# A change to a kernel

A Trainium2 kernel in raw Bass. Each change is traced through the code before it is run; then its result is given, and at the end why.

## The inputs

From the reference program:

~~~python
D_MODEL = 1024
BATCH = 1
SEQ = 256
DEPTH = 2
NORM_EPS = 1e-6
GLA_HEADS = 4
GLA_DV = D_MODEL // 8
GLA_DK = GLA_DV // 2
GLA_LOWRANK = 16
GLA_TAU = 16.0
GLA_CHUNK = 64
NSA_HEADS = 8
NSA_KV_GROUPS = 2
NSA_HEAD_DIM = D_MODEL // 16
CMP_BLOCK = 32
CMP_STRIDE = 16
CMP_HIDDEN = 4 * NSA_HEAD_DIM
SEL_BLOCK = 64
N_SELECT = 8
WINDOW = 512
Q_BLOCK = 128
D_INNER = 2 * D_MODEL
SSM_HEAD_DIM = 64
SSM_HEADS = D_INNER // SSM_HEAD_DIM
SSM_GROUPS = 4
SSM_STATE = 128
CONV_K = 4
SSM_CHUNK = 64
CONV_CH = D_INNER + 2 * SSM_GROUPS * SSM_STATE
FFN_DENSE = ((8 * D_MODEL // 3 + 127) // 128) * 128
N_EXPERTS = 8
TOP_K = 2
FFN_EXPERT = 7 * D_MODEL // 2
N_EVEN = (DEPTH + 1) // 2
N_ODD = DEPTH // 2
HYB_SPLITS = (GLA_HEADS * GLA_DK, GLA_HEADS * GLA_DK, GLA_HEADS * GLA_DV, GLA_LOWRANK, GLA_HEADS * GLA_DV,
              NSA_HEADS * NSA_HEAD_DIM, 6 * NSA_KV_GROUPS * NSA_HEAD_DIM, 3 * NSA_HEADS)
HYB_IN = sum(HYB_SPLITS)
SSM_SPLITS = (D_INNER, CONV_CH, SSM_HEADS)
def setup_inputs(seed=0):
    out = dict(first_inputs(seed))
    for name, value in second_inputs(seed + 1).items():
        if name != "x":
            out[name + "_2"] = value
    return out
def setup_inputs(seed=0):
    import zlib
    import numpy as np
    out = dict(_drawn_inputs(seed))
    spreads = {}
    factors = {'gla_gk_bias': 5.297,
     'nsa_cmp_pe': 4.675,
     'ssm_conv_b': 4.262,
     'ssm_d': 2.986,
     'pre_norm_gain_2': 2.835,
     'post_norm_gain_2': 3.711,
     'b_ada_2': 2.973}
    for name, (base, spread) in spreads.items():
        noise = np.random.default_rng([zlib.crc32(name.encode()), seed]).standard_normal(out[name].shape)
        drawn = base * np.exp(spread * noise) if base else spread * noise
        out[name] = __import__('jax').numpy.asarray(drawn.astype(out[name].dtype))
    for name, factor in factors.items():
        out[name] = (out[name] * factor).astype(out[name].dtype)
    return out
~~~

## The kernel

This version passes the check below. Parts that the changes do not touch are left out, as marked.

~~~python
import math
import numpy as np
import concourse.bass as bass
from concourse import mybir
from contextlib import ExitStack
F32 = mybir.dt.float32
F32R = mybir.dt.float32r
I32 = mybir.dt.int32
ALU = mybir.AluOpType
ACT = mybir.ActivationFunctionType
AX = mybir.AxisListType
D = 1024
T = 256
NT = 2
KD = 8
# ... lines 16 to 19 left out
HALF = 2048
# ... lines 21 to 31 left out
def const_layout():
# ... lines 33 to 37 left out
    at, out = 0, {}
# ... lines 39 to 42 left out
def param_layout():
# ... lines 44 to 46 left out
    at, out = 0, {}
# ... lines 48 to 53 left out
class Program:
# ... lines 55 to 70 left out
    def leave_branch(self):
        self.fence()
# ... lines 73 to 76 left out
    def put(self, name, build, waits, signal=True):
# ... lines 78 to 95 left out
    def fence(self):
        marks = [(self.sem[n], self.count[n]) for n in self.NAMES[:4]]
        for n in self.NAMES[:4]:
            self.queue[n].append((flat(marks), None, None))
        return marks
# ... lines 101 to 104 left out
    def emit_engine(self, block, name):
        def walk(eng, steps):
            seen = {}
            for waits, build, update in steps:
# ... lines 109 to 112 left out
                if update == "branch":
                    flag, inner = build
                    value = eng.value_load(flag, min_val=0, max_val=2 * T)
                    with eng.If(value > 0):
                        walk(eng, inner)
                elif build is not None:
                    ins = build(eng)
                    if update is not None:
                        ins.then_inc(*update)
        {"tensor": block.tensor, "vector": block.vector, "scalar": block.scalar,
         "gpsimd": block.gpsimd, "sync": block.sync}[name](lambda eng: walk(eng, self.queue[name]))
def flat(waits):
    out = []
    for w in waits:
        if w is None:
            continue
        if isinstance(w, list):
            out += flat(w)
        else:
            out.append(w)
    return out
class Slots:
# ... lines 135 to 143 stand in the diff
        self.last[i] = list(tokens)
class Ring:
    def __init__(self, P, slots, order):
        self.P, self.slots, self.order = P, slots, order
        self.asked, self.ready = [], {}
        if order is not None:
            self.chan = [P.channel(f"s_w{i}") for i in range(len(slots))]
            for n in range(len(slots)):
                self.load(n, None)
    def load(self, n, after):
        if self.order is None or n >= len(self.order):
            return
        i = n % len(self.slots)
        src, width = self.order[n]
        self.ready[n] = self.P.dma("sync", self.chan[i], self.slots[i][:, 0:width], src, after)
    def next(self, src, width=HALF):
        n = len(self.asked)
        self.asked.append((src, width))
        return n, self.slots[n % len(self.slots)], self.ready.get(n)
    def done(self, n, *tokens):
        self.load(n + len(self.slots), list(tokens))
class Split:
    def __init__(self, P, ring, high, low, order):
        self.P, self.ring, self.high, self.low, self.order = P, ring, high, low, order
        self.asked, self.ready, self.free = [], {}, [None] * len(high)
        self.made, self.raw, self.first = 0, None, []
# ... lines 170 to 175 stand in the diff
    def make(self, src, width, part):
        P, i = self.P, self.made % len(self.high)
        w = width // 2
        if part == 0:
            self.raw = self.ring.next(src, width)
            self.first = []
        n, raw, loaded = self.raw
        hi, lo, raw = self.high[i][:, 0:w], self.low[i][:, 0:w], raw[:, part * w:part * w + w]
        a = P.act(lambda e: e.activation(hi, raw, ACT.Copy), loaded, self.free[i])
        b = P.dve(lambda e: e.tensor_tensor(lo, raw, hi, ALU.subtract), a, self.free[i])
        self.first += [a, b]
        if part == 1:
            self.ring.done(n, *self.first)
        self.ready[self.made] = [a, b]
        self.made += 1
    def next(self, src, width, part):
        m = len(self.asked)
        self.asked.append((src, width, part))
        if self.order is None:
            self.make(src, width, part)
        elif m == 0:
            for k in range(len(self.high)):
                self.make(*self.order[k])
        i = m % len(self.high)
        return m, (self.high[i][:, 0:width // 2], self.low[i][:, 0:width // 2]), self.ready[m]
    def done(self, m, *tokens):
        self.free[m % len(self.high)] = list(tokens)
        if self.order is not None and m + len(self.high) < len(self.order):
# ... lines 204 to 206 left out
        while self.later and self.later[0][0] <= 0:
            self.later.pop(0)[1]()
class Reload:
    def __init__(self, P, slots):
        self.P, self.slots, self.n = P, slots, 0
        self.chan = [P.channel(f"s_r{i}") for i in range(len(slots))]
        self.free = [None for _ in slots]
    def next(self, src, width=HALF):
        i = self.n % len(self.slots)
        self.n += 1
        return i, self.slots[i], self.P.dma("sync", self.chan[i], self.slots[i][:, 0:width], src, self.free[i])
    def done(self, i, *tokens):
        self.free[i] = list(tokens)
def pipeline(n, stages, lag):
    for i in range(n + lag * (len(stages) - 1)):
        for s, stage in enumerate(stages):
# ... lines 223 to 227 left out
def build_model(nc, d, out, ctx):
    CL, CW = const_layout()
# ... lines 230 to 236 left out
    hH = sb("hH", [128, KD, T], F32R)
    hL = sb("hL", [128, KD, T], F32R)
    rH = sb("rH", [128, HALF], F32R)
    rL = sb("rL", [128, HALF], F32R)
    sw = [sb(n, [128, 8, w], F32R) for n, w in (("dtH", 32), ("dtL", 32), ("roH", 8), ("roL", 8))]
# ... lines 242 to 249 left out
    arena = sb("arena", [128, ARENA])
# ... lines 251 to 255 left out
    def schedule(pairs, order):
        P = Program(nc, ctx, sems)
# ... lines 258 to 260 left out
        def V(name):
            a, w = PL[name]
            return par[:, a:a + w]
        ident, triu, ones = C("ident"), C("triu"), C("ones")
# ... lines 265 to 269 left out
            def get(self, *shape):
                n = int(np.prod(shape))
                assert self.at + n <= ARENA, (self.at, n)
                ap = arena[:, self.at:self.at + n]
                self.at += n
                if len(shape) == 2:
                    ap = ap.rearrange("p (a b) -> p a b", b=shape[1])
                elif len(shape) == 3:
                    ap = ap.rearrange("p (a b c) -> p a b c", b=shape[1], c=shape[2])
                return ap
        AR = Arena()
        head = P.dma("sync", P.channel("s_head"), par[:, :], d["par"])
        ring = Ring(P, ring_mem, order)
        split = Split(P, ring, split_hi, split_lo, pairs)
        first = P.channel("s_first")
        for dst, src in ((X[:, :, :], d["x"].rearrange("(t p) n -> p t n", p=128)), (cst[:, :], d["cst"]), (small[:, :], d["small"]),
                         (postok[:, :], d["pos"]), (d_dtw[:, :, :], d["dtw"])):
# ... lines 287 to 293 left out
        rows32 = small[:, 512:608].rearrange("p (a n) -> p a n", a=3)
        PB = Slots(banks)
        class Hold:
# ... lines 297 to 301 left out
            def back(self):
                PB.bufs = PB.bufs + self.bufs
                PB.last = PB.last + self.last
        def copy_on(which, out_, in_, *waits):
            if which == 0:
                return P.dve(lambda e: e.tensor_copy(out_, in_), *waits)
            return P.act(lambda e: e.activation(out_, in_, ACT.Copy), *waits)
        def tt(out_, a, b, op, *waits):
            return P.dve(lambda e: e.tensor_tensor(out_, a, b, op), *waits)
        def stt(out_, a, s, b, op0, op1, *waits):
            return P.dve(lambda e: e.scalar_tensor_tensor(out=out_, in0=a, scalar=s, in1=b, op0=op0, op1=op1), *waits)
        def ts(out_, a, s1, s2, op0, op1, *waits):
            if op1 is None:
                return P.dve(lambda e: e.tensor_scalar(out_, a, s1, None, op0), *waits)
            return P.dve(lambda e: e.tensor_scalar(out_, a, s1, s2, op0, op1), *waits)
        def recip(out_, a, *waits):
            return P.dve(lambda e: e.reciprocal(out_, a), *waits)
        def actf(out_, in_, f, *waits, bias=0.0, scale=1.0, accum=None):
            if accum is None:
                return P.act(lambda e: e.activation(out_, in_, f, bias=bias, scale=scale), *waits)
            return P.act(lambda e: e.activation(out_, in_, f, bias=bias, scale=scale, accum_out=accum), *waits)
        def mm(out_, a, b, start, stop, *waits, signal=False):
            return P.pe(lambda e: e.matmul(out_, a, b, start=start, stop=stop, skip_group_check=True),
                        *waits, signal=signal)
        def tr(out_, in_, n, *waits):
            return P.pe(lambda e: e.transpose(out_, in_, ident[0:n, 0:n]), *waits)
        def rsqrt(y, v, t0, *waits):
            a = actf(t0, v, ACT.Ln, *waits)
# ... lines 330 to 384 left out
        left = list(background)
        def bg(n=2):
            for _ in range(n):
                if left:
                    left.pop(0)()
# ... lines 390 to 392 left out
        def need_gate(i):
            while i not in gate_tok:
                bg(1)
# ... lines 396 to 399 left out
        t_sw = []
        for full, hi, lo in ((d_dtw[:, :, :], sw[0], sw[1]),
                             (small[:, 608:672].rearrange("p (k n) -> p k n", k=8), sw[2], sw[3])):
            hi, lo = hi[:, :, :], lo[:, :, :]
            a = actf(hi, full, ACT.Copy)
            t_sw += [a, tt(lo, full, hi, ALU.subtract, a)]
        def row_bc(dst, cols, n, *waits):
            toks = []
            for c in range(0, n, 4):
                m = min(4, n - c)
                bi, bank, free = PB.take()
                for j in range(m):
                    tok = mm(bank[:, j * 128:(j + 1) * 128], cols[:, c + j:c + j + 1].broadcast_to([128, 128]), ident, True, True,
                             free, *waits, signal=(j == m - 1))
                toks.append(copy_on(1, dst[:, c * 128:(c + m) * 128], bank[:, 0:m * 128], tok))
                PB.give(bi, toks[-1])
            return toks
        def norm_mod(i):
# ... lines 418 to 420 left out
            toks = [actf(xn[:, t, :], X[:, t, :], ACT.Square, accum=ss[:, t:t + 1]) for t in range(NT)]
            b = ts(v, ss, 1.0 / D, EPS, ALU.mult, ALU.add, toks)
            b = rsqrt(y, v, t0, b)
            fulls = Slots([AR.get(4, 128) for _ in range(2)])
            done = []
            for t in range(NT):
                x1 = ts(xn[:, t, :], X[:, t, :], y[:, t:t + 1], None, ALU.mult, None, b)
                for h in range(2):
                    bi, bank, free = PB.take()
                    for j in range(4):
                        k = 4 * h + j
                        p = tr(bank[:, j * 128:(j + 1) * 128], xn[:, t, k * 128:(k + 1) * 128], 128, x1, free)
                    fi, full, ffree = fulls.take()
                    ends = []
                    for j in range(4):
                        k = 4 * h + j
                        o_, i_ = full[:, j, :], bank[:, j * 128:(j + 1) * 128]
                        a_, s_ = mods[:, i, 8 + k:9 + k], mods[:, i, k:k + 1]
                        if h == 1:
                            ends.append(ts(o_, i_, a_, s_, ALU.mult, ALU.add, p, ffree))
                        else:
                            ends.append(actf(o_, i_, ACT.Identity, p, ffree, bias=s_, scale=a_))
                    cols = slice(t * 128, (t + 1) * 128)
                    hi, lo = hH[:, 4 * h:4 * h + 4, cols], hL[:, 4 * h:4 * h + 4, cols]
                    c1 = actf(hi, full, ACT.Copy, ends)
                    c2 = tt(lo, full, hi, ALU.subtract, c1)
                    fulls.give(fi, c1, c2)
                    PB.give(bi, *ends)
                    done += [c1, c2]
            return done
        def start_phase():
            P.fence()
            AR.reset()
        def mm3(out_, a, b, start, stop, *waits, signal=False):
            mm(out_, a[0], b[0], start, False, *waits)
            mm(out_, a[0], b[1], False, False)
            return mm(out_, a[1], b[0], False, stop, signal=signal)
# ... lines 458 to 464 stand in the diff
                for o_, t, c, width, first in outs:
                    for kk in range(2):
                        k = 2 * quarter + kk
                        wp = [x_[:, kk, c:c + width] for x_ in wv]
                        if t is None:
                            hp = [x_[:, k, :] for x_ in (hH, hL)]
                            tok = mm3(o_, wp, hp, k == 0 and first, k == 7, ready, *waits, signal=(kk == 1))
                        else:
                            hp = [x_[:, k, t * 128:(t + 1) * 128] for x_ in (hH, hL)]
                            tok = mm3(o_, hp, wp, k == 0 and first, k == 7, ready, *waits, signal=(kk == 1))
                split.done(m, tok)
            return tok
        def silu_(dst, src, tmp, *waits):
            return actf(dst, src, ACT.Silu, *waits)
        def turn(src, dst, n, *waits, scale=None):
            ends = []
            for k in range(0, n, 2):
                bi, bank, free = PB.take()
                for j in range(2):
                    for t in range(NT):
                        p = tr(bank[:, j * 256 + t * 128:j * 256 + (t + 1) * 128],
                               src[:, t, (k + j) * 128:(k + j + 1) * 128], 128, free, *waits)
                i_ = bank[:, :].rearrange("p (a b) -> p a b", a=2)
                if isinstance(dst, tuple):
                    hi, lo = (v_[:, k:k + 2, :] for v_ in dst)
                    t1 = actf(hi, i_, ACT.Copy, p)
                    tok = tt(lo, i_, hi, ALU.subtract, t1)
                elif scale is None:
                    tok = copy_on((k // 2) % 2, dst[:, k:k + 2, :], i_, p)
                else:
                    tok = ts(dst[:, k:k + 2, :], i_, scale, None, ALU.mult, None, p)
                PB.give(bi, tok)
                ends.append(tok)
            return ends
        rT = tuple(v_[:, :].rearrange("p (k n) -> p k n", k=8) for v_ in (rH, rL))
        def out_proj(pieces, tiles, src, *waits):
            H = Hold(4)
            for k in range(tiles):
                it, part = k // 2, k % 2
                half = src[it // 2, :, HALF * (it % 2):HALF * (it % 2) + HALF]
                m, w, ready = split.next(half, HALF, part)
                for t in range(NT):
                    for c in range(2):
                        tok = mm3(H.bufs[2 * t + c][:, :], [v_[:, k % 8, t * 128:(t + 1) * 128] for v_ in pieces[k // 8]],
                                  [x_[:, c * 512:(c + 1) * 512] for x_ in w], k == 0, k == tiles - 1, ready,
                                  H.last[2 * t + c], *waits, signal=(t == 1 and c == 1))
                split.done(m, tok)
            return H, tok
        def add_gated(i, H, tok, tmp):
            gate_bc = AR.get(D)
            gt = row_bc(gate_bc, mods[:, i, 16:24], 8, need_gate(i))
            for t in range(NT):
                for c in range(2):
                    s = slice(c * 512, (c + 1) * 512)
                    a = tt(tmp[:, 2 * t + c, :], H.bufs[2 * t + c][:, :], gate_bc[:, s], ALU.mult, tok, gt)
                    tt(X[:, t, s], X[:, t, s], tmp[:, 2 * t + c, :], ALU.add, a)
                    H.last[2 * t + c] = [a]
            H.back()
        def attend(branches, pairs, finish):
            pbuf = Slots([AR.get(2, 256) for _ in range(4)])
            tbuf = Slots([AR.get(512) for _ in range(3)])
            mbuf = Slots([AR.get(2) for _ in range(4)])
# ... lines 527 to 530 left out
            def scores(i):
# ... lines 532 to 542 left out
                ends = []
# ... lines 544 to 554 left out
            def turns(i):
# ... lines 556 to 565 left out
                cp = copy_on(i % 2, pT[:, 0:n * 128], bank[:, 0:n * 128], tok, tfree)
                PB.give(bi, cp)
                stt_[i] = (ti, pT, cp, es)
            def values(i):
                b, t, g = work[i]
                ti, pT, cp, es = stt_.pop(i)
# ... lines 572 to 585 left out
        def hybrid():
# ... lines 587 to 602 left out
            def hyb_item(m, outs, *waits):
                at = off[0]
                off[0] += 8 * m
                return item(d["hyb_w_in"][:, at:at + 8 * m], m, outs, *waits)
            def feat4():
                got = [PB.take() for _ in range(4)]
                p = hyb_item(512, [(g_[1][:, 0:256], None, 128 * j, 128, True) for j, g_ in enumerate(got)], [g_[2] for g_ in got])
                return got, p
            got, p = feat4()
            for j, (bi, bank, _) in enumerate(got):
                PB.give(bi, copy_on(j % 2, (qa if j < 2 else ka)[:, j % 2, :], bank[:, 0:256], p))
            for dst in (va, ra):
                got = [PB.take() for _ in range(NT)]
# ... lines 616 to 618 left out
            got, p = feat4()
            for j, (bi, bank, _) in enumerate(got):
                PB.give(bi, ts(qb[:, j, :], bank[:, 0:256], 0.125, None, ALU.mult, None, p))
            got, p = feat4()
            for j, (bi, bank, _) in enumerate(got):
                if j < 2:
                    dst = kc2 if j == 0 else vc2
                    ends = []
# ... lines 627 to 633 left out
            got = [PB.take() for _ in range(NT)]
            p = hyb_item(296, [(g_[1][:, 0:296], t, 0, 296, True) for t, g_ in enumerate(got)], [g_[2] for g_ in got])
            for t, (bi, bank, _) in enumerate(got):
                e1 = copy_on(1, vs[:, t, :], bank[:, 0:256], p)
                e2 = copy_on(1, lr[:, t, :], bank[:, 256:272], p)
# ... lines 639 to 647 left out
            def gla():
# ... lines 649 to 674 left out
                e2 = []
# ... lines 676 to 679 left out
                e1 = actf(eb, z, ACT.Exp, t2)
# ... lines 681 to 686 left out
                ends = []
# ... lines 688 to 696 left out
                for t in range(NT):
                    for odd in range(2):
# ... lines 699 to 703 left out
                        ab = att[:, 2 * t + odd, :]
                        a = ts(ab, bank[:, 0:256], 3e38, -3e38, ALU.min, ALU.max, p)
                        PB.give(bi, a)
                        ab = ab.rearrange("p (q n) -> p q n", q=2)
# ... lines 708 to 710 left out
                got = []
# ... lines 712 to 731 left out
                last = []
# ... lines 733 to 772 left out
            def compressed():
# ... lines 774 to 828 left out
                for g in range(2):
# ... lines 830 to 837 left out
                    ends = [tt(pc[:, t, 4 * g:4 * g + 4, :], bv[:, t, :, 0:15], cb_[:, t, 4 * g:4 * g + 4, :], ALU.add, p)
# ... lines 839 to 853 left out
                for i in range(4):
                    b2, bk2, free2 = PB.take()
                    for j in range(4):
                        p = tr(bk2[0:15, j * 128:(j + 1) * 128], pv[:, 4 * i + j, :], 128, a, free2)
                    cp = copy_on(i % 2, pcT[i][0:15, :, :], bk2[0:15, :].rearrange("p (a b) -> p a b", a=4), p)
# ... lines 859 to 888 left out
            def finish(b, t, bank, sums, toks):
                r = recip(sums, sums, toks)
                r = tt(sums, sums, gb[:, t, 1 + b:24:3], ALU.mult, r)
                a = tt(tmpo[t], bank[:, :].rearrange("p (h n) -> p h n", h=8), sums.unsqueeze(2).broadcast_to([128, 8, 64]),
# ... lines 893 to 897 left out
            P.fence()
            e = turn(mix, rT, 8)
            AR.at = 0
            H, tok = out_proj((rT,), 8, d["hyb_w_out"], e)
            P.fence()
            add_gated(0, H, tok, AR.get(4, 512))
        def ffn(gu, down_, tiles, after_h, load=None, hx=None):
            us = units(tiles)
            H = Hold(4)
            if load is None:
                aslots = Slots([[v_[:, i * 1024:(i + 1) * 1024].rearrange("p (k n) -> p k n", k=4) for v_ in (rH, rL)]
                                for i in range(2)])
            else:
                aslots = Slots([AR.get(4, T) for i in range(2)])
            sslots = Slots([AR.get(2, T) for i in range(2)])
            state = {}
            def evac(bi, bank, p, ab, j, afree):
                si, sl, sfree = sslots.take()
                a = actf(sl[:, 0, :], bank[:, 0:256], ACT.Silu, p, sfree)
                if load is not None:
                    m = [tt(ab[:, j, :], sl[:, 0, :], bank[:, 256:512], ALU.mult, a, afree)]
                    PB.give(bi, *m)
                else:
                    m = tt(sl[:, 1, :], sl[:, 0, :], bank[:, 256:512], ALU.mult, a)
                    PB.give(bi, m)
                    c1 = actf(ab[0][:, j, :], sl[:, 1, :], ACT.Copy, m, afree)
                    m = [c1, tt(ab[1][:, j, :], sl[:, 1, :], ab[0][:, j, :], ALU.subtract, c1, afree)]
                sslots.give(si, *m)
                return m
            def up(u):
                f, nt = us[u]
                ai, ab, afree = aslots.take()
                ends = []
                for it in range(nt // 2):
                    src = gu[f // 2 + it, :, :]
                    got = [PB.take() for _ in range(2)]
                    outs = [(g_[1][:, 256 * r:256 * r + 256], None, 256 * r + 128 * q, 128, r == 0)
                            for q, g_ in enumerate(got) for r in range(2)]
                    free = [g_[2] for g_ in got]
                    if load is None:
                        p = item(src, 512, outs, free, after_h)
                    else:
                        for half in range(2):
                            n, w, ready = load.next(src[:, half * HALF:(half + 1) * HALF])
                            wv = w.rearrange("p (k n) -> p k n", k=4)
                            for o_, _, c, width, first in outs:
                                for kk in range(4):
                                    k = 4 * half + kk
# ... lines 946 to 953 stand in the diff
                ai, ab, ends = state.pop(u)
                for kk in range(nt):
# ... lines 956 to 962 stand in the diff
                        n, raw, ready = load.next(src)
                    if load is not None:
                        w = [raw[:, part * QUARTER:(part + 1) * QUARTER]]
                    for t in range(NT):
                        for c in range(2):
                            o_, cs_, ts_ = H.bufs[2 * t + c][:, :], slice(c * 512, (c + 1) * 512), slice(t * 128, (t + 1) * 128)
                            first, last_ = f + kk == 0, f + kk == tiles - 1
                            sig = t == 1 and c == 1
                            if load is None:
                                tok = mm3(o_, [v_[:, kk, ts_] for v_ in ab], [x_[:, cs_] for x_ in w], first, last_,
                                          ready, ends, H.last[2 * t + c], signal=sig)
                            else:
                                tok = mm(o_, ab[:, kk, ts_], w[0][:, cs_], first, last_, ready, ends,
                                         H.last[2 * t + c], signal=sig)
                    if load is None:
                        split.done(n, tok)
                    elif part == 1:
                        load.done(n, tok)
                aslots.give(ai, tok)
                return tok
            up(0)
# ... lines 984 to 989 stand in the diff
            start_phase()
            h = norm_mod(1)
            H, tok = ffn(d["dense_gu"], d["dense_down"], DENSE_TILES, h)
            add_gated(1, H, tok, AR.get(4, 512))
        def moe():
            start_phase()
            xn_at = AR.at
            h = norm_mod(3)
            xn = arena[:, xn_at:xn_at + NT * D].rearrange("p (t n) -> p t n", t=NT)
            acc = AR.get(NT, D)
            lg = AR.get(NT, 8)
            gt = AR.get(NT, 8)
            sel = AR.get(NT, 8)
            posm = AR.get(NT, 8)
# ... lines 1004 to 1009 left out
            zero = P.dve(lambda e: e.memset(acc, 0.0))
            prev = []
            gates = []
            for t in range(NT):
                bi, bank, free = PB.take()
                for k in range(KD):
                    p = mm3(bank[:, 0:8], [v_[:, k, t * 128:(t + 1) * 128] for v_ in (hH, hL)], [v_[:, k, :] for v_ in sw[2:4]],
                            k == 0, k == 7, h, free, t_sw, signal=(k == 7))
                a = copy_on(0, lg[:, t, :], bank[:, 0:8], p)
# ... lines 1019 to 1023 left out
                c = tt(wk[:, 0:1], m8[:, 1:2], m8[:, 0:1], ALU.subtract, a, prev)
                c = actf(wk[:, 1:2], wk[:, 0:1], ACT.Exp, c)
                c = ts(wk[:, 2:3], wk[:, 1:2], 1.0, None, ALU.add, None, c)
# ... lines 1027 to 1029 left out
                x1 = ts(oh, C("iota"), f8[:, 1:2], None, ALU.is_equal, None, b, prev)
                x2 = ts(sl, C("iota"), f8[:, 0:1], None, ALU.is_equal, None, b)
                x3 = ts(g, sl, wk[:, 3:4], None, ALU.mult, None, x2, c)
                x3 = stt(g, oh, wk[:, 4:5], g, ALU.mult, ALU.add, x1, x3)
# ... lines 1034 to 1038 left out
            mm(bank[:, 0:8], C("striu"), sel[:, 0, :], True, True, gates, free)
            mm(bank[:, 8:16], C("striu"), sel[:, 1, :], True, False)
            p = mm(bank[:, 8:16], ones, sel[:, 0, :], False, True, signal=True)
            pf, sf, of = (v.rearrange("p t n -> p (t n)") for v in (posm, sel, over))
            a = stt(pf, bank[:, 0:16], 1.0, sf, ALU.add, ALU.mult, p)
            PB.give(bi, a)
            pos_tok = ts(pf, pf, -1.0, None, ALU.add, None, a)
            a = ts(of, pf, float(CAP), None, ALU.is_ge, None, pos_tok)
# ... lines 1047 to 1049 left out
            p = mm(bank[:, 0:1], ones, wk[:, 5:6], True, True, r, free, signal=True)
            fl = copy_on(0, flag[:, :], bank[:, 0:1], p)
# ... lines 1052 to 1065 left out
            def gather(e_):
                di, dm, a, ci, cm, b = state.pop(("m", e_))
                hi, hg, hfree = hgs.take()
                ends = []
                got = [PB.take() for _ in range(2)]
# ... lines 1071 to 1079 left out
                def evac(q):
                    bi, bank, free, p = got[q]
                    fi, full, ffree = fulls.take()
                    es = [actf(full[:, j, :], bank[:, j * CAP:(j + 1) * CAP], ACT.Identity, p, ffree,
                               bias=mods[:, 3, 4 * q + j:4 * q + j + 1], scale=mods[:, 3, 8 + 4 * q + j:9 + 4 * q + j])
                          for j in range(4)]
                    PB.give(bi, *es)
                    c1 = actf(hg[0][:, 4 * q:4 * q + 4, :], full, ACT.Copy, es, hfree)
                    split.after(1, lambda: lows(q, fi, full, c1))
# ... lines 1089 to 1095 left out
            def gates_turned(e_, ci, cm, b):
# ... lines 1097 to 1101 left out
                def evac():
                    c = copy_on(1, ct[0:CAP, :, :], bank[0:CAP, 0:256].rearrange("p (t n) -> p t n", t=2), p, tfree)
                    PB.give(bi, c)
                    state["g", e_] = (ti, ct, c)
                split.after(2, evac)
            def masks(e_):
                di, dm, dfree = disp.take()
                a = [ts(dm[:, t, :], C("iotac"), posm[:, t, e_:e_ + 1], None, ALU.is_equal, None, pos_tok, dfree) for t in range(NT)]
                ci, cm, cfree = comb.take()
# ... lines 1111 to 1114 left out
            NI = EXPERT_TILES // 2
            def up(q):
                e_, it = q // NI, q % NI
                hi, hg, hend = state[e_][0:3]
                bi, bank, free = PB.take()
                for quarter in range(4):
                    half, part = quarter // 2, quarter % 2
# ... lines 1122 to 1137 left out
            def flip(q):
# ... lines 1139 to 1141 left out
                ai, ab, afree, ends = state["a", q // 2]
# ... lines 1143 to 1148 left out
                def evac():
                    c1 = actf(o_[0], i_, ACT.Copy, p, afree)
                    c2 = tt(o_[1], i_, o_[0], ALU.subtract, c1, afree)
                    PB.give(bi, c2)
                    ends.extend([c1, c2])
                split.after(1, evac)
            def down(v):
                e_, u = v // 7, v % 7
                ai, ab, _, ends = state.pop(("a", v))
                for kk in range(4):
                    it, part = kk // 2, kk % 2
# ... lines 1160 to 1193 left out
            for q in range(n_items + 2):
                e_, it = q // NI, q % NI
# ... lines 1196 to 1205 left out
                if it in (3, 6) and 1 <= e_ < N_EXP:
                    scatter(e_ - 1, it // 3 - 1)
                if q >= n_items - 1:
                    split.flush()
            split.flush()
            for t in range(NT):
                scatter(N_EXP - 1, t)
                split.flush()
            H.back()
            P.enter_branch(flag[0:1, 0:1])
            PB.last = [[] for _ in PB.last]
            AR.at = after_acc
            own = [AR.get(HALF) for _ in range(2)]
            hx = AR.get(KD, T)
            again = Reload(P, own)
            for t in range(NT):
                for q in range(2):
                    bi, bank, free = PB.take()
                    for j in range(4):
                        k = 4 * q + j
                        p = tr(bank[:, j * 128:(j + 1) * 128], xn[:, t, k * 128:(k + 1) * 128], 128, free)
                    es = [ts(hx[:, 4 * q + j, t * 128:(t + 1) * 128], bank[:, j * 128:(j + 1) * 128],
# ... lines 1228 to 1230 left out
            P.fence()
            mark = AR.at
            last = {(t, c): None for t in range(NT) for c in range(2)}
            for e_ in range(N_EXP):
                gi, di = e_ * 14, e_ * 7 * 128
                AR.at = mark
                H, tok = ffn(d["moe_gu"][gi:gi + 14, :, :], d["moe_down"][di:di + 7 * 128, :], EXPERT_TILES, None, again, hx)
                for t in range(NT):
                    for c in range(2):
                        s = slice(c * 512, (c + 1) * 512)
                        a = stt(acc[:, t, s], H.bufs[2 * t + c][:, :], over[:, t, e_:e_ + 1], acc[:, t, s], ALU.mult, ALU.add,
                                tok, last[t, c])
                        last[t, c] = a
                        H.last[2 * t + c] = [a]
                H.back()
                P.fence()
            P.leave_branch()
            PB.last = [[] for _ in PB.last]
            AR.at = after_acc
# ... lines 1250 to 1253 left out
                tt(X[:, t, :], X[:, t, :], acc[:, t, :], ALU.add, a)
        def mamba():
            start_phase()
            h = norm_mod(2)
            P.fence()
            AR.reset()
            z = AR.get(NT, 2048)
            x = AR.get(NT, 2048)
            BC = AR.get(8, T)
            Bm = AR.get(4, 128)
            dtb = AR.get(NT, 32)
            a_ = AR.get(NT, 32)
            cum = AR.get(NT, 32)
            ecum = AR.get(32)
            dte = AR.get(32)
            sp = AR.get(NT, 32)
            sp2 = AR.get(NT, 32)
            base = AR.at
# ... lines 1272 to 1277 stand in the diff
                         [g_[2] for g_ in got])
                for t, (bi, bank, _) in enumerate(got):
                    zi, zt, zfree = tmpz.take()
                    e1 = silu_(z[:, t, j * 512:(j + 1) * 512], bank[:, :], zt, p, zfree)
                    tmpz.give(zi, e1)
                    PB.give(bi, e1)
            cw = V("convw").rearrange("p (f k) -> p f k", k=4)
            zero = []
            for r in raw.bufs:
                zero.append(P.dve(lambda e, r=r: e.memset(r[:, 0:3], 0.0)))
            wdt = None
            for j in range(6):
                got = [PB.take() for _ in range(4)]
                p = item(d["ssm_w_in"][4 + j, :, :], 512, [(g_[1][:, 0:256], None, q * 128, 128, True) for q, g_ in enumerate(got)],
                         [g_[2] for g_ in got])
                for q, (bi, bank, _) in enumerate(got):
                    f = 4 * j + q
                    ri, r, rfree = raw.take()
                    c0 = copy_on(1, r[:, 3:T + 3], bank[:, 0:256], p, rfree, zero)
                    PB.give(bi, c0)
                    ci, c, cfree = cv.take()
                    dst = BC[:, f - 16, :] if f >= 16 else c
                    b = ts(dst, r[:, 0:T], cw[:, f, 0:1], V("convb")[:, f:f + 1], ALU.mult, ALU.add, c0, cfree)
                    for k in range(1, 4):
                        b = stt(dst, r[:, k:k + T], cw[:, f, k:k + 1], dst, ALU.mult, ALU.add, b)
                    tz = r[:, 3:T + 3]
                    b = silu_(dst, dst, tz, b)
                    raw.give(ri, b)
                    if f < 16:
                        b2, bk2, free2 = PB.take()
                        for t in range(NT):
                            p2 = tr(bk2[:, t * 128:(t + 1) * 128], c[:, t * 128:(t + 1) * 128], 128, b, free2)
                        cv.give(ci, p2)
                        cp = copy_on(1, x[:, :, f * 128:(f + 1) * 128], bk2[:, 0:256].rearrange("p (a b) -> p a b", a=2), p2)
# ... lines 1312 to 1344 stand in the diff
            c2 = copy_on(1, Bm, bank[:, :].rearrange("p (a b) -> p a b", a=4), p)
            PB.give(bi, c2)
            P.fence()
            AR.at = base
            xd = Slots([AR.get(8, 64) for _ in range(2)])
            xe = Slots([AR.get(8, 64) for _ in range(2)])
            cbm = Slots([AR.get(128) for _ in range(2)])
            assert not left
            Mt = Slots([AR.get(8, 128), macc[:, 2048:3072].rearrange("p (a b) -> p a b", a=8)])
            Sg = macc[:, 0:2048].rearrange("p (a b) -> p a b", a=4)
            ys = Slots([AR.get(8, 64) for _ in range(3)])
            ss = AR.get(8)
            rr = AR.get(8)
            t8 = AR.get(8)
            s_tok = {}
# ... lines 1360 to 1365 left out
            def wide(col):
                return col.unsqueeze(2).broadcast_to([128, 8, 64])
            def decays(i):
# ... lines 1369 to 1371 left out
                for q in range(2):
                    bi, bank, free = PB.take()
                    for r in range(4):
                        hh = 8 * g + 4 * q + r
                        p = mm(bank[:, r * 128:(r + 1) * 128], a_[:, t, hh:hh + 1].broadcast_to([128, 128]), triu, True, True,
                               free, signal=(r == 3))
                    for r in range(4):
                        hh = 8 * g + 4 * q + r
                        args.append(ts(M[:, 4 * q + r, :], bank[:, r * 128:(r + 1) * 128], cum[:, t, hh:hh + 1], 0.0,
                                       ALU.subtract, ALU.min, p, mfree))
                    PB.give(bi, args[-1])
                e = actf(M, M, ACT.Exp, args)
                bi, bank, free = PB.take()
                p = mm(bank[:, 0:128], BC[:, g, tsl], BC[:, 4 + g, tsl], True, True, free, signal=True)
                ci, cb, cfree = cbm.take()
                c = tt(cb, bank[:, 0:128], triu, ALU.mult, p, cfree)
                PB.give(bi, c)
                di, xdt, dfree = xd.take()
                a = tt(xdt, xg, wide(dtb[:, t, gs]), ALU.mult, dfree)
                state[i] = (mi, M, e, ci, cb, c, di, xdt, a)
            def products(i):
                t, g, tsl, xg, gs = parts(i)
                mi, M, e, ci, cb, c, di, xdt, a = state[i]
                m = tt(M, M, cb.unsqueeze(1).broadcast_to([128, 8, 128]), ALU.mult, e, c)
                cbm.give(ci, m)
                b2, bk2, free2 = PB.take()
                if t == 0:
                    ei, xet, efree = xe.take()
                    b = tt(xet, xg, wide(dte[:, gs]), ALU.mult, efree)
                    p2 = mm(bk2[:, :], Bm[:, g, :], xet.rearrange("p r n -> p (r n)"), True, True, b, free2, signal=True)
                    xe.give(ei, p2)
                    s_tok[g] = copy_on(1, Sg[:, g, :], bk2[:, :], p2)
                    PB.give(b2, s_tok[g])
                else:
                    b = None
                    p2 = mm(bk2[:, :], BC[:, 4 + g, tsl], Sg[:, g, :], True, True, s_tok[g], free2, signal=True)
# ... lines 1408 to 1413 left out
            def gated(i):
                t, g, tsl, xg, gs = parts(i)
                bi, bank, p, b2, bk2, p2, a, b = state.pop(i)
# ... lines 1417 to 1437 left out
            for g in range(4):
# ... lines 1439 to 1442 left out
                for q in range(0, 4, 2):
# ... lines 1444 to 1450 left out
                    ends = []
# ... lines 1452 to 1484 left out
        def second(l, rope):
# ... lines 1486 to 1496 left out
            tz = AR.get(512)
            mark = AR.at
            tzf = None
            for part in range(2):
# ... lines 1501 to 1503 left out
                for i in range(4):
                    got = [PB.take() for _ in range(NT)]
                    p = item(d["w_in2"][l * 8 + part * 4 + i, :, :], 512,
                             [(g_[1][:, :], t, 0, 512, True) for t, g_ in enumerate(got)], [g_[2] for g_ in got])
                    for t, (bi, bank, _) in enumerate(got):
# ... lines 1509 to 1511 left out
                        else:
                            dst = v if i == 2 else qkv[i]
                            e = copy_on(t, dst[:, t, :], bank[:, :], p)
                        PB.give(bi, e)
                        if i < 2:
# ... lines 1517 to 1525 left out
                            b2 = tt(t2, rt[2], rt[3], ALU.add, a1, a2, a3, a4)
                            toks = [b1, b2]
                e1 = turn(qkv[0], qT, 4, toks, scale=0.125)
                e2 = turn(qkv[1], kT, 4, toks)
# ... lines 1530 to 1614 left out
def constants():
    CL, CW = const_layout()
    c = np.zeros((128, CW), np.float32)
    def put(name, a):
        at, w = CL[name]
# ... lines 1620 to 1725 left out
~~~

## The check

Each version is built for the chip and then run in the instruction-level simulator with its race detector on. The run must end, and the outputs must be finite and agree with the reference within bounds. A version can fail by a data race, a semaphore race, a deadlock, NaN or inf, wrong values, a read of memory that it has not written, or a refusal by the build. The simulator fills memory that was never written with NaN and refuses most reads of bytes that still belong to an earlier tile.

## Change 1, to the kernel above

~~~diff
--- before.py
+++ after.py
@@ -135,9 +135,11 @@
     def __init__(self, bufs):
         self.bufs, self.last, self.at = bufs, [[] for _ in bufs], 0
     def take(self):
+        assert any(v is not None for v in self.last), "all are taken"
+        while self.last[self.at % len(self.bufs)] is None:
+            self.at += 1
         i = self.at % len(self.bufs)
         self.at += 1
-        assert self.last[i] is not None, "taken and not given back"
         self.last[i], last = None, self.last[i]
         return i, self.bufs[i], last
     def give(self, i, *tokens):
@@ -170,6 +172,9 @@
         self.later = []
     def after(self, n, step):
         self.later.append([n, step])
+    def spread(self, steps):
+        if next(steps, self) is not self:
+            self.after(1, lambda: self.spread(steps))
     def flush(self):
         while self.later:
             self.later.pop(0)[1]()
@@ -458,7 +463,7 @@
         def item(src, n, outs, *waits):
             for quarter in range(4):
                 half, part = quarter // 2, quarter % 2
-                if part == 0:
+                if part == 1:
                     bg(1)
                 m, w, ready = split.next(src[:, half * 4 * n:(half + 1) * 4 * n], 4 * n, part)
                 wv = [x_.rearrange("p (k n) -> p k n", k=2) for x_ in w]
@@ -946,8 +951,13 @@
                                     p = mm(o_, wv[:, kk, c:c + width], hx[:, k, :], k == 0 and first, k == 7, ready, free,
                                            signal=(kk == 3))
                             load.done(n, p)
-                    for q, (bi, bank, _) in enumerate(got):
-                        ends += evac(bi, bank, p, ab, 2 * it + q, afree)
+                    def both(got=got, p=p, it=it):
+                        for q, (bi, bank, _) in enumerate(got):
+                            ends.extend(evac(bi, bank, p, ab, 2 * it + q, afree))
+                    if load is None:
+                        split.after(1, both)
+                    else:
+                        both()
                 state[u] = (ai, ab, ends)
             def down(u):
                 f, nt = us[u]
@@ -956,7 +966,7 @@
                     it, part = kk // 2, kk % 2
                     src = down_[u * 128:(u + 1) * 128, it * HALF:(it + 1) * HALF]
                     if load is None:
-                        if part == 0:
+                        if part == 1:
                             bg(1)
                         n, w, ready = split.next(src, HALF, part)
                     elif part == 0:
@@ -984,6 +994,8 @@
             for u in range(len(us)):
                 if u + 1 < len(us):
                     up(u + 1)
+                elif load is None:
+                    split.flush()
                 tok = down(u)
             return H, tok
         def dense():
@@ -1272,6 +1284,36 @@
             raw = Slots([AR.get(T + 3) for _ in range(3)])
             cv = Slots([AR.get(T) for _ in range(3)])
             tmpz = Slots([AR.get(512) for _ in range(2)])
+            def steps_of_time():
+                bi, bank, free = PB.take()
+                for t in range(NT):
+                    for k in range(KD):
+                        p = mm3(bank[:, 32 * t:32 * t + 32], [v_[:, k, t * 128:(t + 1) * 128] for v_ in (hH, hL)],
+                                [v_[:, k, :] for v_ in sw[0:2]], k == 0, k == 7, h, free, t_sw, signal=(k == 7))
+                b = tt(sp, bank[:, 0:64].rearrange("p (t n) -> p t n", t=2), rows32[:, 0, :].unsqueeze(1).broadcast_to([128, NT, 32]),
+                       ALU.add, p)
+                PB.give(bi, b)
+                c = ts(sp2, sp, -1.0, None, ALU.mult, None, b)
+                c = tt(sp2, sp, sp2, ALU.max, c)
+                c = actf(sp2, sp2, ACT.Exp, c, scale=-1.0)
+                c = actf(sp2, sp2, ACT.Ln, c, bias=1.0)
+                ea = actf(dte, rows32[:, 1, :], ACT.Exp)
+                yield
+                c = stt(dtb, sp, 0.0, sp2, ALU.max, ALU.add, c)
+                c = stt(a_, dtb, -1.0, dte.unsqueeze(1).broadcast_to([128, NT, 32]), ALU.mult, ALU.mult, c, ea)
+                bi, bank, free = PB.take()
+                for t in range(NT):
+                    p = mm(bank[:, t * 32:(t + 1) * 32], triu, a_[:, t, :], True, True, c, free, signal=True)
+                p = mm(bank[:, 64:96], ones, a_[:, 0, :], True, True, signal=True)
+                c = copy_on(0, cum, bank[:, 0:64].rearrange("p (a b) -> p a b", a=2), p)
+                e1 = tt(dte, bank[:, 64:96], cum[:, 0, :], ALU.subtract, c)
+                PB.give(bi, e1, c)
+                yield
+                e1 = actf(dte, dte, ACT.Exp, e1)
+                actf(ecum, cum[:, 1, :], ACT.Exp, c)
+                yield
+                tt(dte, dte, dtb[:, 0, :], ALU.mult, e1)
+            split.spread(steps_of_time())
             for j in range(4):
                 got = [PB.take() for _ in range(NT)]
                 p = item(d["ssm_w_in"][j, :, :], 512, [(g_[1][:, :], t, 0, 512, True) for t, g_ in enumerate(got)],
@@ -1312,33 +1354,7 @@
                         PB.give(b2, cp)
                     else:
                         cv.give(ci, *cfree)
-            bg(len(left))
-            for t in range(NT):
-                bi, bank, free = PB.take()
-                for k in range(KD):
-                    p = mm3(bank[:, 0:32], [v_[:, k, t * 128:(t + 1) * 128] for v_ in (hH, hL)], [v_[:, k, :] for v_ in sw[0:2]],
-                            k == 0, k == 7, free, t_sw, signal=(k == 7))
-                s1, s2 = sp[:, t, :], sp2[:, t, :]
-                b = tt(s1, bank[:, 0:32], rows32[:, 0, :], ALU.add, p)
-                PB.give(bi, b)
-                b2_ = ts(s2, s1, -1.0, None, ALU.mult, None, b)
-                b2_ = tt(s2, s1, s2, ALU.max, b2_)
-                b2_ = actf(s2, s2, ACT.Exp, b2_, scale=-1.0)
-                b2_ = actf(s2, s2, ACT.Ln, b2_, bias=1.0)
-                b2_ = stt(dtb[:, t, :], s1, 0.0, s2, ALU.max, ALU.add, b2_)
-                ea = actf(s2, rows32[:, 1, :], ACT.Exp, b2_)
-                stt(a_[:, t, :], dtb[:, t, :], -1.0, s2, ALU.mult, ALU.mult, b2_, ea)
-            P.fence()
-            bi, bank, free = PB.take()
-            for t in range(NT):
-                p = mm(bank[:, t * 32:(t + 1) * 32], triu, a_[:, t, :], True, True, free, signal=True)
-            p = mm(bank[:, 64:96], ones, a_[:, 0, :], True, True, signal=True)
-            c = copy_on(0, cum[:, :, :], bank[:, 0:64].rearrange("p (a b) -> p a b", a=2), p)
-            e1 = tt(dte, bank[:, 64:96], cum[:, 0, :], ALU.subtract, c)
-            e1 = actf(dte, dte, ACT.Exp, e1)
-            e1 = tt(dte, dte, dtb[:, 0, :], ALU.mult, e1)
-            e2 = actf(ecum, cum[:, 1, :], ACT.Exp, c)
-            PB.give(bi, e1, c)
+            print("left", len(left)); bg(len(left))
             bi, bank, free = PB.take()
             for g in range(4):
                 p = tr(bank[:, g * 128:(g + 1) * 128], BC[:, g, 0:128], 128, free)
~~~

### Trace

1. The diff, hunk by hunk.
- `Slots.take` now skips slots whose `last` is `None`; this touches `PB` and every other `Slots`.
- `Split.spread` runs a generator one section per `after(1, ...)`.
- `item` and `ffn.down`: `bg(1)` moves from `part == 0` to `part == 1`.
- `ffn.up`: the evacuation of two PSUM banks is deferred through `split.after(1, both)` when `load is None`. `ffn` flushes before the last `down`.
- `mamba`: the dt block becomes `steps_of_time`, started before the `z` items. It touches `sp`, `sp2`, `dtb`, `a_`, `cum`, `dte`, `ecum` and two banks.
- The old block is removed, with its `P.fence()`. A `print` is added.

2. `Slots.take`. The assert guarantees a free slot, so the `while` ends within one round. The returned `last` carries the tokens of the latest `give`. Lines 204 to 206 are left out; the printed `while self.later and self.later[0][0] <= 0` stands at the end of `Split.done`, so a step with count 1 is taken to run at the next `done`.

3. Dense `ffn`, banks. PSUM has 8 banks and `Hold(4)` removes 4, leaving at most 4. Item `it=0` takes two banks, and `both` is deferred. Item `it=1` takes two more before its first `split.done`, so up to 4 are held. At that `done` the first pair is evacuated and given back. A `bg(1)` at part 0 would have met 4 held banks. At `part == 1` it comes after the `done` of quarter 0, when two are free again. In `down`, `kk=0` ends in `split.done`, so the `bg(1)` at `kk=1` also finds the banks returned. The bodies of `background` are left out.

4. Does `down(u)` wait for every evacuation of unit `u`? Order: `up(0)`, `up(1)`, `down(0)`, `up(2)`, `down(1)`, and so on.
- The last `both` of `up(0)` runs in the first quarter of `up(1)`'s first item, and `ends.extend` fills the list stored in `state[0]` before `down(0)` pops it.
- The last `both` of `up(1)` runs at `kk=0` of `down(0)`. It extends the `ends` local to `up(1)` and writes the other slot of `aslots`, under that call's `afree`.
- On the last unit, `both` of `up(last)` has already run inside `down(last-1)`, and `elif load is None: split.flush()` covers a single-unit case.

`got`, `p` and `it` are bound as defaults, so late execution uses the right banks. `aslots`: `up(u+1)` takes the slot given by `down(u-1)`, whose token reaches `evac` as `afree`. This closes. With `load` set, `both()` runs at once as before.

5. Section 1 of `steps_of_time`, the accumulation. Both tiles now share one bank: t=0 writes columns 0:32 over k=0..7, then t=1 writes 32:64 with `start` at k=0. The Trainium skill, "PSUM — Partial Sum Buffer", states that a first matmul clears the written bits of the whole bank but not the data, and that matmuls start and complete in program order. Group t=0 is finished before t=1 starts, so its sums survive. `p` is the final matmul, and `tt(sp, bank[:, 0:64]..., p)` has one PSUM input. `hH` and `hL` were written before `P.fence()` after `norm_mod(2)`, and `h` is waited on as well. Shapes agree at [128, 2, 32].

6. The chain: `b` → `ts(sp2)` → `tt(sp2)` → `Exp` → `Ln` → `stt(dtb)` → `stt(a_)`, each waiting on the one before. `ea` writes `dte` with no wait; the fence precedes it and no instruction has touched `dte` since. `stt(a_, ..., c, ea)` reads `dte` after `ea`, so that read is ordered.

7. Section 2. `mm(..., triu, a_[:, t, :], ..., c, free)` waits for `a_`, replacing the removed fence. `mm(bank[:, 64:96], ones, a_[:, 0, :])` has no waits but follows those matmuls on TensorE. `copy_on(0, cum, ...)` waits on the last `p`. `e1 = tt(dte, bank[:, 64:96], cum[:, 0, :], subtract, c)` overwrites `dte`. Is the read by `stt(a_)` finished? The chain `stt(a_)` → matmuls → `p` → `c` → `e1` orders it. Both bank readers are on VectorE, and `PB.give(bi, e1, c)` releases after both. No bank is held across a `yield`.

8. Sections 3 and 4 run at the second and third `split.done` of item j=0. `Exp(dte)` waits on `e1`, `Exp(ecum)` on `c`, and the last `tt` on the new `e1`; `dtb` is ordered through the chain of step 7. The fourth `next` exhausts the generator and `spread` stops. During the item 2 banks are held in `got`, and the skipping `take` returns a third. The readers in `decays` and `products` come after `P.fence()` before `AR.at = base`. These buffers lie below `base`, so `raw`, `cv` and `tmpz` do not overlap them.

9. What else did the removed `P.fence()` order? The lines directly after the `print` remain:
`p = tr(bank[:, g * 128:(g + 1) * 128], BC[:, g, 0:128], 128, free)`.
The only wait is `free`. `BC[:, g, :]` is `dst` for f = 16+g, all in j=4, last written by ScalarE in `b = silu_(dst, dst, tz, b)`. For f ≥ 16, `b` goes only to `raw.give(ri, b)`. Before the change the fence lay between that write and the transposes. Now another path is needed.

10. Paths through banks. For f ≥ 16 the banks are released by `c0`, the ScalarE copy. `raw` has 3 slots, so `c0(f)` waits on `rfree`, the `silu_` of f−3. The j=5 item waits on four `free` tokens from banks given earlier. If they include `c0(19)`, that covers `silu_(16)` by a wait. `silu_(17)` and `silu_(18)` precede it in queue order, and `silu_(19)` is issued after it. With 8 banks in rotation, j=4 and j=5 take different fours, so j=5's tokens are older still, from j=3.

11. Paths through the weights. TensorE waits on `ready = [a, b]` from `Split.make`, where `a` is a ScalarE copy. `Split.done` makes part m+len(high) during the item, so copies made during j=5's quarters are queued after `silu_(19)`, and TensorE waits on them if `len(high)` is at most 3. That `a` waits on `loaded` and `self.free[i]`, not on `silu_(19)`. Its VectorE partner waits on `a`. The semaphore of ScalarE is one counter per engine (`self.sem[n], self.count[n]`), so a wait on a later count is met only after the earlier signalling instructions have incremented it, `silu_(19)` included. That would close the gap, subject to the size of `split_hi`, which is left out.

12. The final bank. After j=5's four banks, rotation returns to a bank of j=4, whose `free` is a `c0(16..19)`; with `bg` takes shifting the rotation it may be a `c0(20..23)`. The first alone does not cover `silu_(19)`, so step 11 is the deciding path. With four quarters per item, a lookahead of 2 or 3 makes the last quarter of j=5 wait on a copy queued after the j=4 evacuation, and the transposes follow on TensorE.

13. Weighing. The deferred evacuation, the shared bank and the dt chain close on printed waits. The riskiest access is the transpose of `BC[:, 3, 0:128]` after the lost fence; it is closed by `ready` in `mm3(..., ready, *waits)` of the j=5 item through the counting semaphore. Bank exhaustion inside `bg` is a smaller build risk. The forecast is a pass, with a data race on `BC` as the first alternative.

Verdict before the run: it passes the check (chance of passing: 66 in 100).

### Result

The version failed with a data race.

~~~text
RaceCondition: Single-core race (core 0)
READ(arena) without proper synchronization with prior op WRITE(arena) which is Activation instruction #393, but this READ is only synchronized with Activation instructions through #392.
Prior Instruction I-23441 : ACT Activation wait:S[s_vector]>=625 out=[dt.float32@arena_set+8192:[[16100, 128], [1, 256]]] in=[dt.float32@arena_set+8192:[[16100, 128], [1, 256]], 0, 1, 0] func=ActivationFunctionType.Silu  update:S[s_scalar]++1
Current Instruction I-3636 :  PE Matmult wait:S[s_scalar]>=392 out=[dt.float32@ps2_set:[[512, 128], [1, 128]]] in=[dt.float32@cst_set:[[3056, 128], [1, 128]], dt.float32@arena_set+8192:[[16100, 128], [1, 128]]] start_tensor_calc=True stop_tensor_calc=True is_transpose=True tile_size=(128, 128) tile_position=(0, 0)  update:S[s_tensor]++1
~~~

## Trying a fix

Step 9 found it: `BC[:, 0, :]`, offset 8192, is written by the `Silu` #393 of f=16, while the transpose's `free` reaches only 392. Step 11's `ready` path likely fails because copies run further ahead. Waiting on `b`, the f=23 `silu_`, covers all four transposes.

~~~diff
--- before.py
+++ after.py
@@ -1358,5 +1358,5 @@
             bi, bank, free = PB.take()
             for g in range(4):
-                p = tr(bank[:, g * 128:(g + 1) * 128], BC[:, g, 0:128], 128, free)
+                p = tr(bank[:, g * 128:(g + 1) * 128], BC[:, g, 0:128], 128, free, b)
             c2 = copy_on(1, Bm, bank[:, :].rearrange("p (a b) -> p a b", a=4), p)
             PB.give(bi, c2)
~~~

After the loop `b` is the last ScalarE `silu_`, whose count lies past #393 and past those of f=17 to f=19, so every transposed slice is written first. The wait adds no cycle, since that instruction needs no later transpose, and takes no memory or bank. `Bm` follows `p`, and the next fence orders `dte`, `ecum` and the upper half of `BC`. A second fault hidden in the new banks or deferred steps is the remaining risk. Chance of passing: 88 in 100.

The patched version passed the check.

The run confirms that one wait on `b` orders the transposes in the simulator; the patched version was not run on a chip. It cures the fault without restoring the fence. It orders more than the reads need: the transposes read only f = 16 to 19, yet wait for f = 23. The message of the failing run shows that no wait on TensorE before the read, those on `ready` included, covered #393. The try's reason for this, that the copies run further ahead, rests on the size of `split_hi`, which is left out.

## Why change 1 failed

The rule comes from the Trainium skill, "Trainium Architecture — The Big Picture": engines synchronize only through semaphores, so a read on TensorE needs a wait that covers the write on ScalarE. Before the change, the `P.fence()` in the old dt block supplied that wait for these lines. A chip is exposed too, since the transpose may read values before Silu; whether timing hides this is not run.

The trace in hindsight. Step 9 found the lost fence and the unguarded transpose. Step 11 then offered a path through `ready`, "subject to the size of `split_hi`, which is left out", and step 13 dropped the condition: "it is closed by `ready`". No printed line closed that gap, so the forecast should have been a race.

Step 12 understated the gap: `c0` of f = 16 precedes even the Silu of f = 16, so a bank released by that copy leaves g = 0 exposed before `BC[:, 3, 0:128]`, which step 13 called the riskiest access. The bank exhaustion that step 13 named did not occur: the failing version and the patched version both built.

To carry over. Check each trip of a loop, the first included. A path that depends on an unseen buffer count leaves the question open.
